# A change to a kernel

A Trainium2 kernel in raw Bass. Each change is traced through the code before it is run; then its result is given, and at the end why.

## The inputs

From the reference program:

~~~python
D_MODEL = 1024
BATCH = 1
SEQ = 256
DEPTH = 2
GRID_W = 64
CTX_LEN = 256
N_MIXERS = 4
ALPHA = (2 * DEPTH) ** 0.25
BETA = (8 * DEPTH) ** -0.25
LN_EPS = 1e-5
SHORT_CONV = 3
MOD_CHUNKS = 6
HY_ORDER = 2
HY_BANDS = 8
HY_EMB = 1 + 2 * HY_BANDS
HY_FILTER_W = 64
HY_TARGET = 1e-2
HY_FAST = 0.3
HY_SLOW = 1.5
RW_HEAD = 64
RW_HEADS = D_MODEL // RW_HEAD
RW_DECAY_LORA = 64
RW_AAA_LORA = 64
RW_GATE_LORA = 160
RW_GN_EPS = 64e-5
SSD_INNER = 2 * D_MODEL
SSD_HEAD = 64
SSD_HEADS = SSD_INNER // SSD_HEAD
SSD_STATE = 128
SSD_GROUPS = 4
SSD_CHUNK = 64
GDN_HEAD = 128
GDN_QK_HEADS = D_MODEL // GDN_HEAD
GDN_V_HEADS = 2 * GDN_QK_HEADS
GDN_CHUNK = 64
FFN_DENSE = 2816
N_EXPERTS = 8
TOP_K = 2
FFN_EXPERT = 3584
F32 = jnp.float32
kernel_name = 'hybrid_hyena_rwkv7_ssd_gdn_moe_trunk'
~~~

The reference program's inputs, by name, type and shape:

~~~text
x: float32 [1, 256, 1024]
c: float32 [1, 1024]
ctx: float32 [1, 256, 1024]
c_ctx: float32 [1024]
mod_w: float32 [2, 1024, 6144]
mod_b: float32 [2, 6144]
ln_g: float32 [2, 2, 1024]
ln_b: float32 [2, 2, 1024]
hy_w_in: float32 [1024, 3072]
hy_b_in: float32 [3072]
hy_conv_w: float32 [3, 3072]
hy_conv_b: float32 [3072]
hy_f_w1: float32 [17, 64]
hy_f_b1: float32 [64]
hy_f_w2: float32 [64, 64]
hy_f_b2: float32 [64]
hy_f_freq: float32 [2, 64]
hy_f_w3: float32 [64, 4096]
hy_decay: float32 [4, 1024]
hy_skip: float32 [2, 1024]
hy_w_out: float32 [1024, 1024]
hy_b_out: float32 [1024]
rw_mu: float32 [6, 1024]
rw_w_rkv: float32 [3, 1024, 1024]
rw_w0: float32 [2, 1024]
rw_w1: float32 [2, 1024, 64]
rw_w2: float32 [2, 64, 1024]
rw_a0: float32 [2, 1024]
rw_a1: float32 [2, 1024, 64]
rw_a2: float32 [2, 64, 1024]
rw_g1: float32 [1024, 160]
rw_g2: float32 [160, 1024]
rw_k_k: float32 [1024]
rw_k_a: float32 [1024]
rw_r_k: float32 [16, 64]
rw_lnx_g: float32 [1024]
rw_lnx_b: float32 [1024]
rw_w_out: float32 [1024, 1024]
ssd_w_in: float32 [1024, 5184]
ssd_conv_w: float32 [3, 3072]
ssd_conv_b: float32 [3072]
ssd_dt_bias: float32 [2, 32]
ssd_A_log: float32 [2, 32]
ssd_d_skip: float32 [32]
ssd_norm_g: float32 [2048]
ssd_w_out: float32 [2048, 1024]
gdn_w_in: float32 [1024, 6208]
gdn_conv_w: float32 [3, 4096]
gdn_dt_bias: float32 [2, 16]
gdn_A_log: float32 [2, 16]
gdn_norm_g: float32 [128]
gdn_w_out: float32 [2048, 1024]
ffn_w13: float32 [1, 1024, 5632]
ffn_w2: float32 [1, 2816, 1024]
moe_router: float32 [1, 1024, 8]
moe_w13: float32 [1, 8, 1024, 7168]
moe_w2: float32 [1, 8, 3584, 1024]
~~~

## The kernel

This version passes the check below. Parts that the changes do not touch are left out, as marked.

~~~python
from contextlib import ExitStack
import math
import numpy as np
import concourse.bass as bass
from concourse import mybir
F32 = mybir.dt.float32
F32R = mybir.dt.float32r
I32 = mybir.dt.int32
U32 = mybir.dt.uint32
ALU = mybir.AluOpType
ACT = mybir.ActivationFunctionType
AXX = mybir.AxisListType.X
P = 128
D = 1024
KT = D // P
SEQ = 256
T = 2 * SEQ
# ... lines 18 to 60 left out
def constants():
    f64 = np.float64
    i = np.arange(P)
    ident = np.eye(P)
    mean = np.full((P, P), 1.0 / D)
    same_head = (i[:, None] // HN == i[None, :] // HN).astype(f64)
    common = np.concatenate([ident, mean, same_head, same_head / HN, np.ones((P, P)),
# ... lines 68 to 154 left out
    last = EC - 1
# ... lines 156 to 168 left out
    return dict(expert_products=pe, expert_copies=act, expert_vectors=dve)
# ... lines 170 to 178 left out
        self.eng, self.sem, self.n = eng, sem, 0
# ... lines 180 to 226 left out
def build(nc, a, out, consts):
    ctx = ExitStack()
    with ctx, nc.allow_non_contiguous_dma(reason="a few short columns"):
        sems = {}
        def sem(name):
            if name not in sems:
                sems[name] = ctx.enter_context(nc.semaphore(name))
            return sems[name]
        arena = ctx.enter_context(nc.sbuf_tensor("arena", [P, ARENA], F32))
        bank = [ctx.enter_context(nc.psum_tensor(f"bank{i}", [P, 512], F32)) for i in range(8)]
# ... lines 237 to 257 left out
        before, slot_no = common[:, 5 * P + N_EXP:6 * P + N_EXP], common[:, 6 * P + N_EXP:]
        ident, meanm, heads1, heads64, ones = (common[:, P * j:P * (j + 1)] for j in range(5))
# ... lines 260 to 267 left out
        XT = sb(KT, T)
# ... lines 269 to 307 left out
        SQ = sb(KT, T)
# ... lines 309 to 368 left out
        last = mark()
# ... lines 370 to 378 left out
        XTOK = sb(2, D)
# ... lines 380 to 383 left out
        most = sb(1)
        passes = sb(1).bitcast(I32)
# ... lines 386 to 390 left out
        diag = XT[:, :, 0:P]
# ... lines 392 to 408 left out
        pickT = split("pick_turned", mark() + 2 * D, 2, P)
# ... lines 410 to 414 left out
        slot_share = sb(8)
# ... lines 416 to 450 left out
        def settle(eng):
            eng.sem_inc(sem("settled"), 1)
# ... lines 453 to 465 left out
        def skip_to(eng, steps, name, item, done=None):
# ... lines 467 to 469 left out
            eng.sem_inc(sem(steps), names.index(name) - first)
# ... lines 471 to 475 left out
        def _(sp):
# ... lines 477 to 548 left out
            with sp.Fori(0, n_passes) as p:
# ... lines 550 to 563 left out
                sp.wait_ge(sem("routed"), 2)
                sp.reg_load(n_passes, passes[0:1, 0:1])
# ... lines 566 to 570 left out
        def _(pe):
# ... lines 572 to 577 left out
            for j, n in enumerate(ROW_FILL):
                last = pe.transpose(bank[0][:, j * P:j * P + n], rows[0:n, j, :], ident[0:n, 0:n])
# ... lines 580 to 595 left out
            def mod_turn(layer):
                pe.wait_ge(sem("mod_taken"), 6 * (layer + 1))
                picked = ident.rearrange("p (g r) -> p g r", r=32)[:, :, 0:2]
# ... lines 599 to 606 left out
            for n in range(2):
# ... lines 608 to 632 left out
                for o in range(8):
                    c, f, half = o // 4, o // 2 % 2, o % 2
                    if o >= 4:
                        pe.wait_ge(sem("spectrum_taken"), 8 * n + o - 3)
                    for tt in range(2):
                        last = pe.matmul(bank[o % 4][:, :], fwd[:, tt, c * SEQ + f * P:c * SEQ + (f + 1) * P],
                                         kcs[:, c, tt, half * 512:half * 512 + 512], start=(tt == 0), stop=(tt == 1))
                    last.then_inc(sem("spectrum_full"), 1)
                if n == 0:
                    pe.wait_ge(sem("window"), 8)
                    for k in range(KT):
                        if k >= 2:
                            pe.wait_ge(sem("x_taken"), k - 1)
                        for t in range(NB):
                            last = pe.transpose(bank[4 + k % 2][:, t * P:(t + 1) * P], xin[:, t, k * P:(k + 1) * P], ident)
                        last.then_inc(sem("x_turned"), 1)
            mod_turn(0)
# ... lines 650 to 661 stand in the diff
                pe.wait_ge(sem("conv_done"), m + 1)
                if m >= 2:
                    pe.wait_ge(sem("v_taken"), m - 1)
                for t in range(NB):
                    last = pe.transpose(bank[4 + m % 2][:, t * P:(t + 1) * P], cv[m % 2][:, t * P:(t + 1) * P], ident)
                last.then_inc(sem("v_turned"), 1)
            for m in range(24):
                if m % 2 == 0:
                    s = rg.loaded_slot()
                if m >= 4:
                    pe.wait_ge(sem("proj_taken"), m - 3)
                w = ring[s].rearrange("p (k n) -> p k n", n=256)[:, :, (m % 2) * P:(m % 2 + 1) * P]
                for k in range(KT):
                    last = pe.matmul(bank[m % 4][:, :], w[:, k, :], UT[:, k, :], start=(k == 0), stop=(k == KT - 1))
                last.then_inc(sem("proj_full"), 1)
                if 1 <= m <= KT:
                    turn_v(m - 1)
# ... lines 679 to 708 left out
            def turn_z(g):
                half, s = g // 2, g % 2
                pe.wait_ge(sem("long_taken"), 4 * (g + 2))
                for tt in range(2):
                    for ct in range(4):
                        last = pe.transpose(bank[6 + tt][:, ct * P:(ct + 1) * P],
                                            X1[:, 4 * half + ct, s * SEQ + tt * P:s * SEQ + tt * P + P], ident)
# ... lines 716 to 734 left out
            pe.matmul(bank[ln_banks(1)[0]][:, :], meanm, SQ[:, 4, :], start=True, stop=False)
            pe.wait_ge(sem("residual_done"), 8)
            pe.matmul(bank[ln_banks(1)[0]][:, :], meanm, XT[:, KT - 1, :], start=False, stop=True)\
                .then_inc(sem("ln_mean"), 1)
            ln_var(1)
            def hidden(f):
# ... lines 741 to 743 left out
                pe.wait_ge(sem("hidden_taken"), f + 1)
# ... lines 745 to 756 left out
            pe.wait_ge(sem("hidden_taken"), FT + 2)
# ... lines 758 to 773 left out
            for j in range(3):
                pe.wait_ge(sem("mean_sum"), 6 + j + 1)
                pe.matmul(b, meanm, SQ[:, 4 + j, :], start=(j == 0), stop=False)
            for k in (6, 7):
                pe.wait_ge(sem("residual_done"), 8 + k + 1)
                last = pe.matmul(b, meanm, XT[:, k, :], start=False, stop=(k == 7))
            last.then_inc(sem("ln_mean"), 1)
            ln_var(2)
            pe.sem_inc(sem("pair_products"), len(STEPS["pair_products"]))
            pe.sem_inc(sem("ahead_products"), len(STEPS["ahead_products"]))
# ... lines 784 to 792 left out
            def lora_gate():
                pe.wait_ge(sem("xm_ready"), 4 * KT)
                for r0, r1 in ((0, P), (P, GATE_LORA)):
                    b = bank[2 + r0 // P]
                    for k in range(KT):
                        last = pe.matmul(b[0:r1 - r0, 0:SEQ], lg1[:, k, r0:r1], XM[:, k, 0:SEQ], start=(k == 0),
                                         stop=(k == KT - 1))
                last.then_inc(sem("lora_full"), 1)
            pe.wait_ge(sem("ld_table1"), 32)
            mm = pe.matmul
            def turn(b, src):
                for t in range(NB):
                    last = pe.transpose(bank[b][:, t * P:(t + 1) * P], src[:, t * P:(t + 1) * P], ident)
# ... lines 806 to 1049 left out
                    ahead_queries(i + 1, range(0, 4))
                else:
                    out_products(16, 19)
                step(pe, "pair_copies", "out_copy", i)
                mm(bank[4][:, 0:SEQ], heads64, YF, start=True, stop=True)\
                    .then_inc(sem("pair_products"), one("pair_products", "mean_sum"))
                if more:
                    ahead_queries(i + 1, range(4, KT))
                else:
                    out_products(19, 23)
                step(pe, "pair_copies", "square", i)
                mm(bank[5][:, 0:SEQ], heads64, YS, start=True, stop=True)\
                    .then_inc(sem("pair_products"), one("pair_products", "var_sum"))
                if more:
                    ahead_gate(i + 1)
                else:
                    out_products(23, OUT_TILES)
# ... lines 1067 to 1076 stand in the diff
                ahead_values(0, [k])
            pe.wait_ge(sem("xm_ready"), 6 * KT)
            ahead_queries(0, range(KT))
            pe.wait_ge(sem("lora_taken"), 4)
            ahead_gate(0)
            for i in range(KT - 1):
                pair(i, True)
            pair(KT - 1, False)
            pe.wait_ge(sem("pair_done"), 2)
            pe.sem_inc(sem("expert_products"), len(STEPS["expert_products"]))
            def mean3(n):
                pe.wait_ge(sem("residual_done"), 16 + n + 1)
                return pe.matmul(bank[ln_banks(3)[0]][:, 0:SEQ], meanm, XT[:, OUT_ORDER[n], seg[1]], start=(n == 0),
                                 stop=(n == KT - 1))
            for n, m in enumerate(OUT_ORDER):
                if n >= 4:
                    mean3(n - 4)
# ... lines 1094 to 1098 left out
            for k in range(KT):
                pe.wait_ge(sem("ln_square"), 16 + k + 1)
                last = pe.matmul(bank[ln_banks(3)[1]][:, 0:SEQ], meanm, SQ[:, k, 0:SEQ], start=(k == 0), stop=(k == KT - 1))
            last.then_inc(sem("ln_var"), 1)
            pe.wait_ge(sem("diag_ready"), 1)
            for half in range(2):
                last = pe.matmul(bank[half][:, :], ones, diag[:, 4 * half:4 * half + 4, :], start=True, stop=True)
            last.then_inc(sem("row_full"), 1)
            pe.wait_ge(sem("ld_router"), 16)
            for k in range(KT):
                pe.wait_ge(sem("u_ready"), 3 + k)
                last = pe.matmul(bank[4][0:N_EXP, 0:SEQ], rt_w[:, k, :], UT[:, k, seg[1]], start=(k == 0), stop=(k == KT - 1))
            last.then_inc(sem("logits_full"), 1)
            for tt in range(2):
                for k in range(KT):
                    last = pe.transpose(bank[(6, 7, 2, 3)[2 * tt + k // 4]][:, (k % 4) * P:(k % 4) * P + P],
                                        UT[:, k, SEQ + tt * P:SEQ + tt * P + P], ident)
                if tt == 0:
                    last.then_inc(sem("tok_full"), 1)
                    pe.wait_ge(sem("logits_turned"), 1)
                    for t in range(2):
                        turned = pe.transpose(bank[5][:, t * N_EXP:(t + 1) * N_EXP], logit_t[0:N_EXP, t * P:(t + 1) * P],
# ... lines 1121 to 1126 stand in the diff
            pe.matmul(places[:, 8:16], ones, chosen[:, 0, :], start=True, stop=False)
            pe.matmul(places[:, 8:16], before, chosen[:, 1, :], start=False, stop=True)
            pe.matmul(places[:, 16:24], ones, chosen[:, 0, :], start=True, stop=False)
            pe.matmul(places[:, 16:24], ones, chosen[:, 1, :], start=False, stop=True).then_inc(sem("places_full"), 1)
            def gather(b0):
                for k in range(KT):
                    for tt in range(2):
                        last = pe.matmul(bank[b0 + k // 4][:, (k % 4) * P:(k % 4) * P + P],
                                         UTOK[:, tt, k * P:(k + 1) * P], pick[:, tt, :], start=(tt == 0), stop=(tt == 1))
                return last
            def hidden_products(kind, c, item):
                b0 = 0 if kind == "gate" else 2
                for n in range(PIECES):
                    step(pe, "expert_vectors", f"low_{kind}{c}_{n}", item)
                    s = LOADS.index((kind, c, n // 2)) % ERN
                    wh, wl = high_piece(kind, n), piece(kind, low[s], n // 2, n % 2)
                    for kk in range(2):
# ... lines 1144 to 1149 left out
                    last.then_inc(sem("expert_products"), 1)
            def turn_hidden(c, item):
                step(pe, "expert_vectors", f"h{c}", item)
                for f in range(EF):
                    last = pe.transpose(bank[6 + f // 4][:, (f % 4) * P:(f % 4) * P + P], HTOK[:, f * P:f * P + P], ident)
                spare = bank[7][:, 3 * P:4 * P]
                if c < 2:
                    last = pe.transpose(spare, pick[:, c, :], ident)
# ... lines 1158 to 1161 left out
                last.then_inc(sem("expert_products"), 1)
            def down_products(c, item):
                step(pe, "expert_vectors", f"hidden_low{c}", item)
                for n in range(PIECES):
                    step(pe, "expert_vectors", f"low_down{c}_{n}", item)
                    half, i_ = n // 2, n % 2
                    s = LOADS.index(("down", c, half)) % ERN
                    wh, wl = high_piece("down", n), piece("down", low[s], half, i_)
                    for f in range(4 * i_, EF if i_ else 4):
                        for x, w_ in ((HTH, wh), (HTH, wl), (HTL, wh)):
                            last = pe.matmul(bank[4 + half][:, :], x[:, f, :], w_[:, f - 4 * i_, :],
                                             start=(c == 0 and f == 0 and x is HTH and w_ is wh),
                                             stop=(c == EC - 1 and f == EF - 1 and x is HTL))
                    last.then_inc(sem("expert_products"), 1)
            def spread(item):
                step(pe, "expert_vectors", "yg_low", item)
                for o in range(4):
                    tt, half = divmod(o, 2)
# ... lines 1180 to 1195 stand in the diff
            with pe.Fori(0, n_passes) as p:
                with pe.Fori(0, N_EXP) as e:
                    item = p * N_EXP + e
                    for c in range(EC):
                        if c == 0:
                            step(pe, "expert_vectors", "xg_low", item)
                        else:
                            step(pe, "expert_copies", f"silu{c - 1}", item)
                        hidden_products("gate", c, item)
                        if c == 0:
                            spread(item)
                            step(pe, "expert_vectors", f"h{EC - 1}", item - 1)
                        else:
                            if c == 1:
                                step(pe, "expert_vectors", "added3", item)
                            turn_hidden(c - 1, item)
                        hidden_products("up", c, item)
# ... lines 1213 to 1218 left out
                    gather(0).then_inc(sem("expert_products"), 1)
# ... lines 1220 to 1223 left out
        def _(act):
# ... lines 1225 to 1247 left out
            def take_mod(layer, ch):
                act.wait_ge(sem("mod_full"), 24 * layer + 4 * ch + 4)
                act.copy(mod_rows[layer][:, ch, :], bank[6 + ch % 2][:, 0:256]).then_inc(sem("mod_taken"), 1)
            for n in range(2):
# ... lines 1252 to 1262 left out
                for o in range(8):
                    act.wait_ge(sem("spectrum_full"), 8 * n + o + 1)
                    c, f, half = o // 4, o // 2 % 2, o % 2
                    act.copy(KSP[:, 4 * n + 2 * c + f, half * 512:half * 512 + 512], bank[o % 4][:, :])\
                        .then_inc(sem("spectrum_taken"), 1)
                if n == 0:
                    for k in range(KT):
                        act.wait_ge(pe_x, k + 1)
                        act.copy(XT[:, k, :], bank[4 + k % 2][:, :]).then_inc(sem("x_taken"), 1)
            def ready_log():
                act.activation(eps[:, 4:5], eps[:, 0:1], ACT.Ln)
            def ln_squares(n):
                for j in range(4):
                    act.wait_ge(sem("ln_centred"), 8 * (n - 1) + 2 * j + 2)
                    act.activation(SQ[:, 2 * j:2 * j + 2, :], XT[:, 2 * j:2 * j + 2, :], ACT.Square)\
                        .then_inc(sem("ln_square"), 2)
# ... lines 1279 to 1284 left out
            for m in range(24):
# ... lines 1286 to 1290 left out
                if 1 <= m <= KT:
                    act.wait_ge(sem("v_turned"), m)
                    act.copy(ZT[:, :, (m - 1) * P:m * P], bank[4 + (m - 1) % 2][:, :].rearrange("p (t c) -> p t c", t=NB))\
# ... lines 1294 to 1296 left out
            for g in range(4):
                half, s = g // 2, g % 2
                for tt in range(2):
                    act.wait_ge(sem("z_turned"), 2 * g + tt + 1)
                    act.copy(ZT[:, 2 * s + tt, half * 512:half * 512 + 512], bank[6 + tt][:, :]).then_inc(sem("z_taken"), 1)
            rw = Ring(act, w_loaded)
            rw.n = ffn_start
            def upper(f):
                s = rw.loaded_slot()
                act.wait_ge(up_loaded[s], rw.it16 + 16 * ((rw.n - 1 - ffn_start) // RN + 1))
                if not isinstance(f, int) or f >= 2:
                    act.wait_ge(sem("hidden_taken"), f + 1)
                act.copy(WH[s % 2], ring[s].rearrange("p (c n) -> p c n", n=P)).then_inc(sem("ffn_high"), 1)
# ... lines 1310 to 1315 left out
            for j in range(4):
                act.wait_ge(sem("ln_scaled"), 2 * j + 2)
                for k in (2 * j, 2 * j + 1):
                    for s in range(2):
                        last = act.activation(UH[k // 4][:, k % 4, seg[s]], XT[:, k, seg[s]], ACT.Identity,
                                              bias=per_stream(fold_shift[0], k, s), scale=per_stream(fold_scale[0], k, s))
                last.then_inc(sem("u_high"), 1)
            def silu(f, j):
                act.wait_ge(sem("hidden_full"), f + 1)
                act.wait_ge(sem("sil_free"), f + 1)
# ... lines 1326 to 1328 left out
            for c in range(FT // 2):
                s = rw.loaded_slot()
                act.wait_ge(sem("hidden_full"), FT + c - 1)
                act.copy(WH[s % 2], ring[s].rearrange("p (c n) -> p c n", n=P)).then_inc(sem("ffn_high"), 1)
                act.wait_ge(sem("hidden_mult"), 2 * c + 2)
                act.copy(HH[c % 2], H[:, 2 * c:2 * c + 2, :]).then_inc(sem("ffn_high"), 1)
# ... lines 1335 to 1344 left out
            for j in range(4):
                act.wait_ge(sem("ln_scaled"), 8 + 2 * j + 2)
                for k in (2 * j, 2 * j + 1):
                    for s in range(2):
                        last = act.activation(UP[:, k, s, 1:SEQ + 1], XT[:, k, seg[s]], ACT.Identity,
# ... lines 1350 to 1361 left out
            act.copy(HA, bank[1][:, :]).then_inc(sem("lora_taken"), 1)
# ... lines 1363 to 1366 left out
            def lora_gate():
                act.wait_ge(sem("lora_full"), 3)
                act.activation(G1a, bank[2][:, 0:SEQ], ACT.Sigmoid).then_inc(sem("lora_taken"), 1)
                act.activation(G1b[0:32, :], bank[3][0:32, 0:SEQ], ACT.Sigmoid).then_inc(sem("lora_taken"), 1)
            def ahead_keys(j):
                step(act, "ahead_products", "keys", j)
                act.copy(Kf, bank[4][:, :]).then_inc(sem("ahead_copies"), one("ahead_copies", "key_copy"))
# ... lines 1374 to 1398 left out
            def ahead_values(j):
                step(act, "ahead_products", "values", j)
                act.copy(Vf, bank[6][:, :]).then_inc(sem("ahead_copies"), one("ahead_copies", "value_copy"))
            def ahead_queries(j):
                step(act, "ahead_products", "queries", j)
                act.copy(Rf, bank[7][:, 0:SEQ]).then_inc(sem("ahead_copies"), one("ahead_copies", "query_copy"))
            def ahead_gate(j):
                step(act, "ahead_products", "gate", j)
                act.copy(Gn, bank[6][:, 0:SEQ]).then_inc(sem("ahead_copies"), one("ahead_copies", "gate"))
            def pair(i, more):
                def first_copy(lv, h):
                    step(act, "pair_products", f"first_{lv}_{h}", i)
                    act.copy(YP[h].rearrange("p x c -> p (x c)"), bank[h][:, :])\
                        .then_inc(sem("pair_copies"), one("pair_copies", f"first_copy_{lv}_{h}"))
                def z_copy(h):
                    step(act, "pair_products", f"z_{h}", i)
                    act.copy(Q[:, 2 * h:2 * h + 2, :, C:P].rearrange("p d b c -> p (d b) c"),
                             bank[6 + h][:, :].rearrange("p (x c) -> p x c", c=C))\
                        .then_inc(sem("pair_copies"), one("pair_copies", f"z_copy_{h}"))
                for h in range(2):
                    step(act, "pair_vectors", f"joined_0_{h}", i)
                    act.copy(AB[h].rearrange("p x c -> p (x c)"), bank[h][:, :])\
                        .then_inc(sem("pair_copies"), one("pair_copies", f"score_copy_{h}"))
                for d in range(2):
                    step(act, "pair_products", f"a_turned_{d}", i)
                    act.copy(Q[:, d::2, :, 0:C], bank[6 + d][:, :].rearrange("p (b h c) -> p h b c", h=2, c=C))\
# ... lines 1425 to 1427 left out
                for d in range(2):
                    step(act, "pair_products", f"b_turned_{d}", i)
                    act.copy(Btok[d], b4(4 + d)).then_inc(sem("pair_copies"), one("pair_copies", f"b_copy_{d}"))
                first_copy(1, 0)
                step(act, "pair_products", "k_turned_0", i)
                act.copy(Ktok[0], b4(6)).then_inc(sem("pair_copies"), one("pair_copies", "k_copy_0"))
                first_copy(1, 1)
                step(act, "pair_products", "k_turned_1", i)
                act.copy(Ktok[1], b4(7)).then_inc(sem("pair_copies"), one("pair_copies", "k_copy_1"))
                step(act, "pair_products", "v_turned", i)
                act.copy(Vt, b4(5)).then_inc(sem("pair_copies"), one("pair_copies", "v_copy"))
# ... lines 1439 to 1450 left out
                for h in range(2):
                    for d in range(2):
                        step(act, "pair_products", f"wu_{h}{d}", i)
                        act.copy(Q[:, 2 * h + d, :, :], b4(h if d == 0 else 2 + h))\
# ... lines 1455 to 1460 left out
                for s_ in range(2):
                    last = act.copy(YF.rearrange("p (x c) -> p x c", c=C)[:, s_::2, :],
                                    bank[2 + s_][:, 0:2 * C].rearrange("p (x c) -> p x c", c=C))
                last.then_inc(sem("pair_copies"), one("pair_copies", "out_copy"))
                step(act, "pair_vectors", "centred", i)
                act.activation(YS, YN, ACT.Square).then_inc(sem("pair_copies"), one("pair_copies", "square"))
                if more:
                    ahead_queries(i + 1)
                step(act, "pair_products", "var_sum", i)
                act.activation(YS, bank[5][:, 0:SEQ], ACT.Ln, bias=eps[:, 1:2])\
                    .then_inc(sem("pair_copies"), one("pair_copies", "log_var"))
                step(act, "pair_copies", "log_var", i)
                act.activation(YS, YS, ACT.Exp, scale=-0.5).then_inc(sem("pair_copies"), one("pair_copies", "norm"))
                if more:
                    step(act, "pair_pool", "gate_copy", i)
                    ahead_gate(i + 1)
            act.sem_inc(sem("pair_copies"), len(STEPS["pair_copies"]))
            act.sem_inc(sem("ahead_copies"), len(STEPS["ahead_copies"]))
# ... lines 1479 to 1486 stand in the diff
            ahead_queries(0)
            ahead_gate(0)
            for i in range(KT - 1):
                pair(i, True)
            pair(KT - 1, False)
            ready_log()
            squares3 = SQ[:, :, 0:SEQ]
            for j in range(4):
                act.wait_ge(sem("ln_centred"), 16 + 2 * j + 2)
                act.activation(squares3[:, 2 * j:2 * j + 2, :], XT[:, 2 * j:2 * j + 2, seg[1]], ACT.Square)\
                    .then_inc(sem("ln_square"), 2)
            for name, row in (("ln_g", rowg), ("ln_b", rowb)):
                load("ld_last_rows", row, a[name][1, 1:2, :].partition_broadcast(P))
            ln_root(3, SEQ)
            act.wait_ge(sem("row_full"), 1)
            for half in range(2):
                act.copy(rowG[:, half * 512:half * 512 + 512], bank[half][:, :]).then_inc(sem("row_taken"), 1)
            for k in range(KT):
                act.wait_ge(sem("ln_scaled"), 16 + k + 1)
                act.activation(UT[:, k, seg[1]], XT[:, k, seg[1]], ACT.Identity, bias=mod_b[:, k:k + 1],
                               scale=mod_g[:, k:k + 1]).then_inc(sem("u_ready"), 1)
            for tt in range(2):
                act.wait_ge(sem("tok_full"), tt + 1)
                for h in range(2):
                    act.copy(UTOK[:, tt, h * 512:h * 512 + 512], bank[(6, 7, 2, 3)[2 * tt + h]][:, :])\
# ... lines 1512 to 1522 stand in the diff
                return last
            def hidden_high(c, item):
                step(act, "expert_products", f"turned{c}", item)
                if c < 2:
                    act.copy(pickT[:, c, :], bank[7][:, 3 * P:4 * P])
                for g, n in enumerate((4, EF - 4)):
                    last = act.copy(HTH[:, 4 * g:4 * g + n, :].rearrange("p a b -> p (a b)"), bank[6 + g][:, 0:n * P])
                last.then_inc(sem("expert_copies"), 1)
            def high_digits(kind, c, item, ns=range(PIECES)):
                for n in ns:
                    q = LOADS.index((kind, c, n // 2))
                    if n % 2 == 0:
                        act.wait_ge(sem(f"ew_loaded{q % ERN}"), 16 * len(LOADS) // ERN * item + 16 * (q // ERN + 1))
                    kind0, c0, half0 = LOADS[q - PIECES // 2]
                    step(act, "expert_products", f"{kind0}{c0}_{2 * half0 + n % 2}", item - (1 if q < PIECES // 2 else 0))
                    act.copy(high_piece(kind, n), piece(kind, ering[q % ERN], n // 2, n % 2))\
                        .then_inc(sem("expert_copies"), 1)
            def yield_high(item):
                step(act, "expert_products", f"down{EC - 1}_{PIECES - 1}", item - 1)
                for half in range(2):
                    last = act.activation(YGH[:, half, :], bank[4 + half][:, :], ACT.Copy, scale=slot_share[:, 0:1])
                last.then_inc(sem("expert_copies"), 1)
            act.sem_inc(sem("expert_copies"), len(STEPS["expert_copies"]))
            act.wait_ge(sem("routed"), 2)
            n_passes = act.value_load(passes[0:1, 0:1], min_val=1, max_val=2)
# ... lines 1548 to 1573 left out
            for tt in range(2):
                act.wait_ge(sem("fin_centred"), tt + 1)
                act.activation(XTOK[:, tt, :], OUT[:, tt, :], ACT.Square, accum_out=stat[:, tt, 1:2])\
# ... lines 1577 to 1581 left out
        def _(pool):
# ... lines 1583 to 1594 left out
            for k in range(KT):
                for s in range(2):
                    pool.tensor_scalar(XT[:, k, seg[s]], XT[:, k, seg[s]], float(ALPHA), per_stream(gate_bias, k, s),
# ... lines 1598 to 1610 left out
            for m in range(1, KT - 1):
# ... lines 1612 to 1614 left out
                pool.tensor_tensor(SQ[:, 4, :], XT[:, 0, :] if m == 1 else SQ[:, 4, :], XT[:, m, :], ALU.add)\
                    .then_inc(sem("mean_sum"), 1)
            for k in range(KT):
                pool.wait_ge(sem("u_low"), k // 2 + 1)
                pool.tensor_scalar(XT[:, k, :], XT[:, k, :], kept_scale[0][:, k:k + 1], kept_shift[0][:, k:k + 1],
                                   ALU.mult, ALU.add).then_inc(sem("x_scaled2"), 1)
            for j in range(3):
                pool.wait_ge(sem("residual_done"), 8 + 2 * j + 2)
                pool.tensor_tensor(SQ[:, 4 + j, :], XT[:, 2 * j, :], XT[:, 2 * j + 1, :], ALU.add)\
# ... lines 1624 to 1659 left out
            pool.sem_inc(sem("pair_finish"), len(STEPS["pair_finish"]))
            pool.sem_inc(sem("pair_pool"), len(STEPS["pair_pool"]) - 2)
            pool.sem_inc(sem("ahead_pool"), len(STEPS["ahead_pool"]))
# ... lines 1663 to 1672 left out
            for k in range(KT):
                pool.tensor_scalar(XT[:, k, seg[1]], XT[:, k, seg[1]], kept_scale[1][:, k:k + 1], kept_shift[1][:, k:k + 1],
                                   ALU.mult, ALU.add).then_inc(sem("x_scaled"), 1)
            pool.tensor_tensor(diag, ident.unsqueeze(1).to_broadcast([P, KT, P]),
                               modv[1][:, 5 * KT:6 * KT, 0:1].to_broadcast([P, KT, P]), ALU.mult)\
                .then_inc(sem("diag_ready"), 1)
            for k in range(KT):
                pool.wait_ge(sem("u_ready"), 3 + k)
                pool.tensor_scalar(XT[:, k, seg[1]], XT[:, k, seg[1]], col("ln_g", 2 * KT + k), col("ln_b", 2 * KT + k),
                                   ALU.mult, ALU.add).then_inc(sem("y_ready"), 1)
        @block.vector
        def _(dve):
# ... lines 1685 to 1691 left out
            magic = float(1.5 * 2 ** 23)
# ... lines 1693 to 1711 left out
            for n in range(2):
                for q in range(4):
# ... lines 1714 to 1729 left out
                    dve.sem_inc(sem("taps"), 1)
                    dve.sem_inc(sem("filter_taken"), 1)
# ... lines 1732 to 1746 left out
            def modulate(layer, first, streams=(0, 1)):
                for k in range(KT):
                    for s in streams:
                        last = dve.tensor_scalar(UT[:, k, seg[s]], XT[:, k, seg[s]], mv(layer, first + 1, k, s),
# ... lines 1751 to 1753 left out
            def fold(n, layer, first):
# ... lines 1755 to 1759 left out
                dve.tensor_scalar(kept_scale[n - 1], ln_row("ln_g", n), float(ALPHA), None, ALU.mult)
                dve.tensor_scalar(kept_shift[n - 1], ln_row("ln_b", n), float(ALPHA), None, ALU.mult)
                link(dve.tensor_tensor(fold_shift[n - 1], scale, b, ALU.mult))
                link(dve.tensor_tensor(fold_shift[n - 1], fold_shift[n - 1], shift, ALU.add))
            def residual(n, layer, gate, b0, banks):
                dve.wait_ge(sem(f"x_scaled{n}"), 16 if n == 1 else 8)
                for m in range(KT):
                    dve.wait_ge(sem("out_full"), 8 * (n - 1) + m + 1)
                    for s in range(2):
                        last = dve.scalar_tensor_tensor(out=XT[:, m, seg[s]], in0=bank[b0 + m % banks][:, seg[s]],
                                                        scalar=mv(layer, gate, m, s), in1=XT[:, m, seg[s]],
                                                        op0=ALU.mult, op1=ALU.add)
                    last.then_inc(sem("residual_done"), 1)
            def centre(n):
                dve.wait_ge(sem("ln_mean"), n)
                dve.wait_ge(sem("residual_done"), 8 * n)
                for j in range(4):
# ... lines 1777 to 1785 stand in the diff
                x = XT[:, 2 * j:2 * j + 2, :]
                dve.tensor_tensor(x, x, rstd.unsqueeze(1).to_broadcast([P, 2, T]), ALU.mult).then_inc(sem("ln_scaled"), 2)
            dve.wait_ge(sem("spectrum_full"), 16)
            modulate(0, 0)
            tile, first, n = ROWS["hy_b_out"]
            out_bias = vec[:, tile * P + first:tile * P + first + n]
            dve.tensor_tensor(gate_bias, modv[0][:, 2 * KT:3 * KT, :], out_bias.unsqueeze(2).to_broadcast([P, KT, 2]),
                              ALU.mult).then_inc(sem("folded"), 1)
            fold(1, 0, 3)
            tile, first, n = ROWS["rw_mu"]
            mu = vec[:, tile * P + first:tile * P + first + n]
            dve.tensor_scalar(mu_half, mu, 0.5, None, ALU.mult)
            dve.tensor_scalar(mu_rest, mu, -1.0, 1.0, ALU.mult, ALU.add)
            for p_ in pad:
                link(dve.memset(p_[:, :, 0:1], 0.0))
                link(dve.memset(p_[:, :, SEQ + 1:SEQ + 2], 0.0))
# ... lines 1802 to 1816 left out
            def products(g):
                n, half = g // 4, g // 2 % 2
                cs = slice(half * 512, half * 512 + 512)
                for f in range(2):
# ... lines 1821 to 1828 left out
                    dve.sem_inc(sem("bins_mult"), 1)
# ... lines 1830 to 1833 left out
                    dve.sem_inc(sem("bins_mult"), 1)
                    dve.sem_inc(sem("bins_taken"), 1)
# ... lines 1836 to 1841 left out
            def gating(g):
                n, half, s = g // 4, g // 2 % 2, g % 2
                X = [X1, X2][n]
                for ct in range(4):
                    dve.wait_ge(sem("long_full"), 4 * g + ct + 1)
                    x = X[:, 4 * half + ct, seg[s]].rearrange("p (t e) -> p e t", e=2)
                    dve.tensor_tensor(x, x, bank[4 + ct][:, 0:SEQ].rearrange("p (e t) -> p e t", e=2), ALU.mult)\
                        .then_inc(sem("long_taken"), 1)
            for g in range(8):
                products(g)
                real_sums(g)
                if g >= 1:
                    gating(g - 1)
            gating(7)
            residual(1, 0, 2, 0, 4)
            def lower(f, j):
                s = (ffn_start + j) % RN
                dve.wait_ge(sem("ffn_high"), f + 1)
# ... lines 1860 to 1865 stand in the diff
                dve.wait_ge(sem("ln_scaled"), 2 * j + 2)
                for k in (2 * j, 2 * j + 1):
                    for s in range(2):
                        last = dve.tensor_scalar(UT[:, k, seg[s]], XT[:, k, seg[s]], per_stream(fold_scale[0], k, s),
                                                 per_stream(fold_shift[0], k, s), ALU.mult, ALU.add)
                last.then_inc(sem("u_whole"), 1)
            def u_low(j):
                dve.wait_ge(sem("u_high"), j + 1)
                dve.wait_ge(sem("u_whole"), j + 1)
                g, c = j // 2, 2 * (j % 2)
                dve.tensor_tensor(UL[g][:, c:c + 2, :], UT[:, 2 * j:2 * j + 2, :], UH[g][:, c:c + 2, :].bitcast(F32),
                                  ALU.subtract).then_inc(sem("u_low"), 1)
            dve.wait_ge(sem("ln_rstd"), 1)
            scale_pair(0)
            scale_pair(1)
            turn_on(0)
            scale_pair(2)
            turn_on(1)
            u_low(0)
            scale_pair(3)
            turn_on(2)
            u_low(1)
# ... lines 1888 to 1895 stand in the diff
                                  bank[2 * ((ffn_start + j) % 2) + 1][:, :], ALU.mult).then_inc(sem("hidden_mult"), 1)
                dve.wait_ge(sem("hidden_mult"), f + 1)
                dve.sem_inc(sem("hidden_taken"), 1)
                dve.sem_inc(sem("sil_free"), 1)
            with_loop(dve, FT - 1, lambda f, j: (lower(f + 1, j + 1), hid(f, j)))
            hid(FT - 1, FT - 1)
            for c in range(FT // 2):
                s = (ffn_start + FT + c) % RN
                dve.wait_ge(sem("ffn_high"), FT + 2 * c + 1)
                dve.tensor_tensor(WL[s], ring[s].rearrange("p (c n) -> p c n", n=P), WH[s % 2].bitcast(F32),
                                  ALU.subtract).then_inc(sem("ffn_low"), 1)
                dve.wait_ge(sem("ffn_high"), FT + 2 * c + 2)
                dve.tensor_tensor(HL[c], H[:, 2 * c:2 * c + 2, :], HH[c % 2].bitcast(F32), ALU.subtract)\
                    .then_inc(sem("ffn_low"), 1)
            residual(2, 0, 5, 0, 8)
            link(dve.memset(UP[:, :, :, 0:1], 0.0))
            link(dve.memset(UP[:, :, :, SEQ + 1:SEQ + 2], 0.0))
# ... lines 1913 to 1946 left out
            dve.sem_inc(sem("pair_done"), 1)
# ... lines 1948 to 2099 left out
            dve.sem_inc(sem("pair_vectors"), len(STEPS["pair_vectors"]))
            dve.sem_inc(sem("ahead_vectors"), len(STEPS["ahead_vectors"]))
# ... lines 2102 to 2116 left out
            dve.sem_inc(sem("pair_done"), 1)
# ... lines 2118 to 2129 left out
            for n, m in enumerate(OUT_ORDER):
                dve.wait_ge(sem("out_full"), 16 + n + 1)
                dve.scalar_tensor_tensor(out=XT[:, m, seg[1]], in0=out_sum(m), scalar=mv(1, 2, m, 1), in1=XT[:, m, seg[1]],
# ... lines 2133 to 2135 left out
            for j in range(4):
                x = XT[:, 2 * j:2 * j + 2, seg[1]]
# ... lines 2138 to 2141 left out
            for j in range(4):
                x = XT[:, 2 * j:2 * j + 2, seg[1]]
                dve.tensor_tensor(x, x, rstd[:, 0:SEQ].unsqueeze(1).to_broadcast([P, 2, SEQ]), ALU.mult)\
                    .then_inc(sem("ln_scaled"), 2)
            dve.wait_ge(sem("logits_full"), 1)
            dve.tensor_copy(logit_t[0:N_EXP, :], bank[4][0:N_EXP, 0:SEQ]).then_inc(sem("logits_turned"), 1)
            dve.wait_ge(sem("logits_full"), 2)
            link(dve.tensor_copy(logit, bank[5][:, 0:16].rearrange("p (t e) -> p t e", t=2)))
            for tt in range(2):
                last = dve.max(mx[:, tt, :], logit[:, tt, :])
            link(last)
            for tt in range(2):
                last = dve.max_index(ix.rearrange("p (t e) -> p t e", t=2)[:, tt, :], mx[:, tt, :], logit[:, tt, :])
            link(last)
            link(dve.tensor_copy(ixf.rearrange("p t e -> p (t e)"), ix))
            for tt in range(2):
                last = dve.tensor_scalar(hot[:, tt, :], expert_no, ixf[:, tt, 0:1], None, ALU.is_equal)
            link(last)
            for tt in range(2):
                last = dve.scalar_tensor_tensor(out=chosen[:, tt, :], in0=expert_no, scalar=ixf[:, tt, 1:2],
                                                in1=hot[:, tt, :], op0=ALU.is_equal, op1=ALU.add)
            link(last)
            dve.sem_inc(sem("routed"), 1)
            dve.tensor_tensor(w12[:, :, 0:1], mx[:, :, 1:2], mx[:, :, 0:1], ALU.subtract).then_inc(sem("gap"), 1)
            dve.wait_ge(sem("places_full"), 1)
            link(dve.scalar_tensor_tensor(out=place, in0=bank[5][:, 16:32].rearrange("p (t e) -> p t e", t=2), scalar=1.0,
                                          in1=chosen, op0=ALU.add, op1=ALU.mult))
            for q in range(2):
                last = dve.tensor_scalar(slots[:, :, q * N_EXP:(q + 1) * N_EXP], place, 1.0 + q * P, None, ALU.subtract)
            link(last)
            def choose(item):
                for tt in range(2):
                    last = dve.tensor_scalar(pick[:, tt, :], slot_no, slots[:, tt, bass.ds(item, 1)], None, ALU.is_equal)
                return last
            def gathered_low():
                for g in range(2):
                    last = dve.tensor_tensor(XGL[:, 4 * g:4 * g + 4, :].rearrange("p a b -> p (a b)"), bank[g][:, :],
                                             XGH[:, 4 * g:4 * g + 4, :].bitcast(F32).rearrange("p a b -> p (a b)"),
                                             ALU.subtract)
                return last
            def low_digits(kind, c, item, ns=range(PIECES)):
                for n in ns:
                    s = LOADS.index((kind, c, n // 2)) % ERN
                    step(dve, "expert_copies", f"high_{kind}{c}_{n}", item)
# ... lines 2186 to 2188 left out
            def yield_low(item):
                step(dve, "expert_copies", "yg_high", item)
                for half in range(2):
                    last = dve.scalar_tensor_tensor(out=YGL[:, half, :], in0=bank[4 + half][:, :], scalar=slot_share[:, 0:1],
# ... lines 2193 to 2197 left out
                    step(dve, "expert_products", f"spread{o}", item)
                    sums = OUT[:, tt, half * 512:half * 512 + 512]
                    dve.tensor_tensor(sums, sums, bank[4 + o][:, :], ALU.add).then_inc(sem("expert_vectors"), 1)
            def hidden(c, item):
                step(dve, "expert_products", f"up{c}_{PIECES - 1}", item)
                step(dve, "expert_copies", f"silu{c}", item)
                for v in range(2):
                    last = dve.tensor_tensor(HTOK[:, v * EH:v * EH + EH], sil2[:, v * EH:v * EH + EH],
                                             bank[2 + v][:, 0:EH], ALU.mult)
                last.then_inc(sem("expert_vectors"), 1)
            def hidden_low(c, item):
                step(dve, "expert_copies", f"hidden_high{c}", item)
                for g, n in enumerate((4, EF - 4)):
                    last = dve.tensor_tensor(HTL[:, 4 * g:4 * g + n, :].rearrange("p a b -> p (a b)"),
                                             bank[6 + g][:, 0:n * P],
                                             HTH[:, 4 * g:4 * g + n, :].bitcast(F32).rearrange("p a b -> p (a b)"),
# ... lines 2214 to 2222 stand in the diff
            link(dve.tensor_tensor(w12[:, :, 3:4], w12[:, :, 2:3], w12[:, :, 1:2], ALU.mult))
            for tt in range(2):
                dve.tensor_scalar(comb[:, tt, :], expert_no, ixf[:, tt, 0:1], w12[:, tt, 2:3], ALU.is_equal, ALU.mult)
                last = dve.tensor_scalar(hot[:, tt, :], expert_no, ixf[:, tt, 1:2], w12[:, tt, 3:4], ALU.is_equal, ALU.mult)
            link(last)
            link(dve.tensor_tensor(comb, comb, hot, ALU.add))
# ... lines 2229 to 2235 stand in the diff
            with dve.Fori(0, n_passes) as p:
                with dve.Fori(0, N_EXP) as e:
                    item = p * N_EXP + e
                    for c in range(EC):
                        low_digits("gate", c, item, [0])
                        if c == 0:
                            step(dve, "expert_copies", "xg_high", item)
                            gathered_low().then_inc(sem("expert_vectors"), 1)
                        low_digits("gate", c, item, range(1, PIECES))
                        if c == 0:
                            yield_low(item)
                        if c == 1:
                            hidden(0, item)
                        low_digits("up", c, item)
                        if c == 0:
                            add_spread(item)
                        else:
                            hidden_low(c - 1, item)
                            if c == EC - 1:
                                step(dve, "expert_products", f"turned{c - 1}", item)
                                dve.tensor_copy(slot_share[:, 0:1], bank[7][:, bass.ds(3 * P + item, 1)])
# ... lines 2257 to 2268 left out
            for tt in range(2):
                o = OUT[:, tt, :]
                link(dve.tensor_tensor(o, o, rowG, ALU.mult))
                link(dve.scalar_tensor_tensor(out=o, in0=XTOK[:, tt, :], scalar=float(ALPHA), in1=o, op0=ALU.mult,
                                              op1=ALU.add))
                link(dve.tensor_reduce(stat[:, tt, 0:1], o, AXX, ALU.add))
# ... lines 2275 to 2304 left out
~~~

## The check

Each version is built for the chip and then run in the instruction-level simulator with its race detector on. The run must end, and the outputs must be finite and agree with the reference within bounds. A version can fail by a data race, a semaphore race, a deadlock, NaN or inf, wrong values, a read of memory that it has not written, or a refusal by the build. The simulator fills memory that was never written with NaN and refuses most reads of bytes that still belong to an earlier tile.

## Change 1, to the kernel above

~~~diff
--- before.py
+++ after.py
@@ -650,12 +650,12 @@
             pe.wait_ge(sem("spectrum_taken"), 16)
             def ln_var(n):
                 b = bank[ln_banks(n)[1]][:, :]
-                for k in range(4):
+                for k in range(2):
                     pe.wait_ge(sem("ln_square"), 8 * (n - 1) + k + 1)
                     pe.matmul(b, meanm, SQ[:, k, :], start=(k == 0), stop=False)
-                for j in range(2):
-                    pe.wait_ge(sem("square_pair"), 2 * (n - 1) + j + 1)
-                    last = pe.matmul(b, meanm, SQ[:, 4 + 2 * j, :], start=False, stop=(j == 1))
+                for j in range(1, 4):
+                    pe.wait_ge(sem("square_pair"), 3 * (n - 1) + j)
+                    last = pe.matmul(b, meanm, SQ[:, 2 * j, :], start=False, stop=(j == 3))
                 last.then_inc(sem("ln_var"), 1)
             pe.wait_ge(sem("u_ready"), 2)
             def turn_v(m):
@@ -1067,10 +1067,10 @@
             for k in range(KT):
                 pe.wait_ge(sem("xm_ready"), 2 * KT + k + 1)
                 ahead_keys(0, [k])
+            lora_gate()
             pe.wait_ge(sem("lora_taken"), 2)
             ahead_decay(0)
             ahead_rate(0)
-            lora_gate()
             ahead_key_sum(0)
             for k in range(KT):
                 pe.wait_ge(sem("xm_ready"), 4 * KT + k + 1)
@@ -1121,6 +1121,14 @@
                                               ident[0:N_EXP, 0:N_EXP])
                     turned.then_inc(sem("logits_full"), 1)
             last.then_inc(sem("tok_full"), 1)
+            def turn_y(tt, banks):
+                for k in range(KT):
+                    last = pe.transpose(bank[banks[k // 4]][:, (k % 4) * P:(k % 4) * P + P],
+                                        XT[:, k, SEQ + tt * P:SEQ + tt * P + P], ident)
+                last.then_inc(sem("tok_full"), 1)
+            pe.wait_ge(sem("row_taken"), 2)
+            pe.wait_ge(sem("y_ready"), KT)
+            turn_y(0, (0, 1))
             pe.wait_ge(sem("routed"), 1)
             places = bank[5][:, 16:40]
             pe.matmul(places[:, 0:8], before, chosen[:, 0, :], start=True, stop=True)
@@ -1180,16 +1188,11 @@
                     pe.matmul(bank[4 + o][:, :], pickT[:, tt, :], YGH[:, half, :], start=True, stop=False)
                     pe.matmul(bank[4 + o][:, :], pickT[:, tt, :], YGL[:, half, :], start=False, stop=True)\
                         .then_inc(sem("expert_products"), 1)
-            pe.wait_ge(sem("tok_taken"), 4)
-            pe.wait_ge(sem("row_taken"), 2)
+            pe.wait_ge(sem("tok_taken"), 2)
+            turn_y(1, (6, 7))
+            pe.wait_ge(sem("tok_taken"), 6)
             pe.wait_ge(sem("first_expert"), 1)
             gather(0).then_inc(sem("first_expert"), 1)
-            pe.wait_ge(sem("y_ready"), KT)
-            for tt in range(2):
-                for k in range(KT):
-                    last = pe.transpose(bank[(6, 7, 2, 3)[2 * tt + k // 4]][:, (k % 4) * P:(k % 4) * P + P],
-                                        XT[:, k, SEQ + tt * P:SEQ + tt * P + P], ident)
-            last.then_inc(sem("tok_full"), 1)
             pe.wait_ge(sem("routed"), 2)
             n_passes = pe.value_load(passes[0:1, 0:1], min_val=1, max_val=2)
             pe.wait_ge(sem("tok_taken"), 8)
@@ -1479,8 +1482,8 @@
             ahead_keys(0)
             for k in range(KT):
                 kept(XR, 0, k, 1)
+            lora_gate()
             ahead_rates(0)
-            lora_gate()
             ahead_key_log(0)
             ahead_exps(0)
             ahead_values(0)
@@ -1512,11 +1515,10 @@
                         .then_inc(sem("tok_taken"), 1)
             act.wait_ge(sem("gap"), 1)
             act.activation(w12[:, :, 1:2], w12[:, :, 0:1], ACT.Exp).then_inc(sem("gap_exp"), 1)
-            act.wait_ge(sem("tok_full"), 3)
             for tt in range(2):
+                act.wait_ge(sem("tok_full"), 3 + tt)
                 for h in range(2):
-                    act.copy(XTOK[:, tt, h * 512:h * 512 + 512], bank[(6, 7, 2, 3)[2 * tt + h]][:, :])\
-                        .then_inc(sem("tok_taken"), 1)
+                    act.copy(XTOK[:, tt, h * 512:h * 512 + 512], bank[6 * tt + h][:, :]).then_inc(sem("tok_taken"), 1)
             def copy_gathered():
                 for g in range(2):
                     last = act.copy(XGH[:, 4 * g:4 * g + 4, :].rearrange("p a b -> p (a b)"), bank[g][:, :])
@@ -1777,9 +1779,9 @@
                     x = XT[:, 2 * j:2 * j + 2, :]
                     dve.tensor_tensor(x, x, bank[ln_banks(n)[0]][:, :].unsqueeze(1).to_broadcast([P, 2, T]), ALU.subtract)\
                         .then_inc(sem("ln_centred"), 2)
-                for j in range(2):
-                    dve.wait_ge(sem("ln_square"), 8 * (n - 1) + 4 + 2 * j + 2)
-                    dve.tensor_tensor(SQ[:, 4 + 2 * j, :], SQ[:, 4 + 2 * j, :], SQ[:, 5 + 2 * j, :], ALU.add)\
+                for j in range(1, 4):
+                    dve.wait_ge(sem("ln_square"), 8 * (n - 1) + 2 * j + 2)
+                    dve.tensor_tensor(SQ[:, 2 * j, :], SQ[:, 2 * j, :], SQ[:, 2 * j + 1, :], ALU.add)\
                         .then_inc(sem("square_pair"), 1)
                 dve.wait_ge(sem("ln_centred"), 8 * n)
             def scale_pair(j):
@@ -1860,6 +1862,8 @@
                 dve.tensor_tensor(WL[s], ring[s].rearrange("p (c n) -> p c n", n=P), WH[s % 2].bitcast(F32),
                                   ALU.subtract).then_inc(sem("ffn_low"), 1)
             lower(0, 0)
+            dve.sem_inc(sem("hidden_taken"), 2)
+            dve.sem_inc(sem("sil_free"), 2)
             centre(1)
             fold(2, 1, 0)
             def turn_on(j):
@@ -1888,8 +1892,6 @@
             turn_on(3)
             u_low(2)
             u_low(3)
-            dve.sem_inc(sem("hidden_taken"), 2)
-            dve.sem_inc(sem("sil_free"), 2)
             def hid(f, j):
                 dve.wait_ge(sem("sil_ready"), f + 1)
                 dve.tensor_tensor(Hf[:, bass.ds(f * T, T)], sil[j % 2],
@@ -2214,9 +2216,10 @@
                                              ALU.subtract)
                 last.then_inc(sem("expert_vectors"), 1)
             choose(0).then_inc(sem("first_expert"), 1)
+            link(dve.tensor_reduce(most, bank[5][:, 32:40], AXX, ALU.max))
+            dve.tensor_scalar(passes, most, float(P), 1.0, ALU.is_gt, ALU.add).then_inc(sem("routed"), 1)
             dve.memset(slot_share, 0.0)
             dve.memset(pickT.bitcast(F32), 0.0)
-            link(dve.tensor_reduce(most, bank[5][:, 32:40], AXX, ALU.max))
             dve.wait_ge(sem("gap_exp"), 1)
             link(dve.tensor_scalar(w12[:, :, 0:1], w12[:, :, 1:2], 1.0, None, ALU.add))
             link(dve.reciprocal(w12[:, :, 2:3], w12[:, :, 0:1]))
@@ -2229,7 +2232,6 @@
             for q in range(2):
                 last = dve.tensor_copy(shares[:, :, q * N_EXP:(q + 1) * N_EXP], comb)
             link(last)
-            dve.tensor_scalar(passes, most, float(P), 1.0, ALU.is_gt, ALU.add).then_inc(sem("routed"), 1)
             dve.sem_inc(sem("expert_vectors"), len(STEPS["expert_vectors"]))
             dve.wait_ge(sem("routed"), 2)
             n_passes = dve.value_load(passes[0:1, 0:1], min_val=1, max_val=2)
~~~

### Trace

1. Hunks in order.
- PE `ln_var`: direct squares now k=0,1; pairs now SQ 2, 4, 6; waits on `square_pair` become 3(n-1)+j.
- PE: `lora_gate()` (banks 2, 3) moves ahead of `ahead_decay(0)` and `ahead_rate(0)`.
- PE: new `turn_y`; tt=0 goes to banks 0, 1 before `routed` 1, using `row_taken`, `y_ready`, `tok_full`.
- PE: before the gather, `tok_taken` 2, `turn_y(1, (6, 7))`, `tok_taken` 6; the old transposes into 6, 7, 2, 3 go.
- ACT: `lora_gate()` moves ahead of `ahead_rates(0)`.
- ACT: XTOK copies wait `tok_full` 3+tt and read bank `6 * tt + h`.
- DVE `centre`: three pair sums, j=1..3.
- DVE: `hidden_taken` +2 and `sil_free` +2 move from after `u_low(3)` to before `centre(1)`.
- DVE: the `most` reduction and `passes` with its `routed` increment move ahead of the memsets of `slot_share` and `pickT`.

2. Do the LN variance counts agree? For n=1, ACT posts `ln_square` 2, 4, 6, 8. DVE waits 2j+2 = 4, 6, 8 and adds SQ3 into SQ2, SQ5 into SQ4, SQ7 into SQ6, giving `square_pair` 1, 2, 3. PE reads SQ0 and SQ1 directly, then SQ2, SQ4, SQ6 at counts 1, 2, 3. All eight squares enter once. For n=2, DVE waits 12, 14, 16 and PE waits 4, 5, 6, and three increments were left from n=1. The `start` is on k=0 and the `stop` on j=3. The sum is complete.

3. Does the in-place add into SQ2 collide with a reader? PE no longer reads SQ2 or SQ3 before the pair sum, since its loop is `range(2)`. The Pool sums of the second LN, `SQ[:, 4 + j, :]`, wait `residual_done` 10 and up, which lies after the first variance was consumed through `ln_rstd`. Ordered.

4. `lora_gate` on PE: it waits `xm_ready` 4*KT = 32 and writes banks 2 and 3. ACT takes `lora_full` 3 and raises `lora_taken` from 2 to 4 on the same queue as the earlier increments. PE then waits 2, met whether or not the gate is taken. Could `ahead_decay(0)` overwrite bank 2 or 3 while ACT reads? Its bank is in left-out lines. In the old order the gate had no wait for ACT to drain decay or rate beyond `xm_ready`, which suggests other banks but does not prove it. Could there be a cycle? The ACT order still has `kept(XR, 0, k, 1)` before the gate, but the producer of `xm_ready` 25..32 is left out. No printed line gives a fault.

5. `turn_y(0, (0, 1))`: banks 0 and 1 held the `ones` x `diag` result, read by ACT into rowG with `row_taken` 1, 2. PE waits `row_taken` 2. XT is final at `y_ready` KT = 8, posted by Pool, which waits `u_ready` 3+k from ACT; ACT is not waiting on PE's later work there. `tok_full` goes 1, 2 (UTOK), 3, 4 (y), all from PE. No cycle: ACT's `gap` comes from DVE right after `routed` 1, which needs only logits.

6. `turn_y(1, (6, 7))`: banks 6 and 7 held UTOK tt=0, read under `tok_taken` 1, 2. The wait for 2 covers both. `gather(0)` then writes banks 0 and 1 and waits `tok_taken` 6, that is UTOK's four copies and XTOK tt=0's two, which read banks 0 and 1. For tt=1 ACT waits `tok_full` 4 and reads banks 6, 7 (6*1+h). PE waits `tok_taken` 8 before the loop. Everything closes, including banks 2 and 3, released at 4.

7. XTOK is written earlier than before. It is a new allocation after `last = mark()`, possibly over pair-phase space. The y values depend on the third LN's scale, hence on `residual_done` 24, after the pair phase. No live user appears in the printed lines.

8. `hidden_taken` +2 before `centre(1)`: can PE's `hidden(0)` touch banks 0..3 or UT too early? `residual(1, 0, 2, 0, 4)` read banks 0..3 on DVE, and `ln_mean` waits `residual_done` 8. The hidden products need UH, written by ACT after `ln_scaled` 2, which follows `centre(1)` and `ln_rstd`, so the LN banks are drained by then. This assumes PE waits for `u_high`, `u_whole` and `u_low`; lines 741 to 743 and 745 to 756 are left out. The per-pair increments of these semaphores fit such waits. For f=2, `upper` waits 3 = 2 + the first `hid`, as before. `silu(0)` waits `hidden_full` 1, so `sil` is not written before real products.

9. The `routed` hunk. The new DVE order is: `choose(0)` with `first_expert` 1; reduce `most`; `passes` with `routed` 2; `memset(slot_share, 0.0)`; `memset(pickT...)`; then the `gap_exp` work. Is `passes` itself sound? The reduction is linked, bank 5 columns 32:40 were completed under `places_full` 1, and the readers wait `routed` 2. Sound.

10. Who reads `slot_share` and `pickT` first? PE's `spread(0)` reads pickT after `yg_low` of item 0, an `expert_vectors` count above the prefill that DVE posts after the linked chain following the memsets. That closes. ACT's pickT write in `hidden_high` waits `turned0`, downstream of DVE `h0`. That closes too.

11. ACT's `yield_high(0)` reads `scale=slot_share[:, 0:1]`. Its only wait is `step(act, "expert_products", f"down{EC - 1}_...", item - 1)`; for item 0 this is met by PE's prefill `pe.sem_inc(sem("expert_products"), len(...))`, posted before the third LN. Formerly `routed` 2 came after the memset on DVE and several links, so ACT's `routed` wait ordered the read. Now `routed` 2 precedes the memset.

12. Does anything else on ACT's queue order it? `gap_exp` is ACT's own. The first gather depends on `first_expert` 1, from `choose(0)`, before the memset. `high_digits("gate", 0, 0)` waits `ew_loaded` and, for q < PIECES//2, item -1 products: prefill again. Of the products, only one of item 0 would help, such as `gate0_0`, which needs `low_gate0_0` from DVE. So the read is ordered only if `yield_high` comes after `high_up0` or the silu of c=0. ACT's loop, lines 1548 to 1573, is left out.

13. Where is it likely? DVE runs `yield_low(item)` straight after the gate low digits and before `up`, and PE runs `spread` straight after the gate products. The last gate high digits already wait for the last `down` piece of item-1, exactly what `yield_high` waits for. That places `yield_high` next to the gate digits, before any item-0 product is awaited. The DVE write and ACT read are then unordered. In time the memset would land first, so values would be right; the fault would be the missing order.

14. Weighing: the LN, transpose and gather changes close on printed waits. The moved LoRA gate and the early `hidden_taken` rest on unseen lines but look consistent. The moved `routed` increment removes the one visible order between `memset(slot_share)` and ACT's first `yield_high`. The forecast is a data race on `slot_share`, with doubt because ACT's loop order is unseen.

Verdict before the run: it fails with a data race (chance of passing: 36 in 100).

### Result

The version failed with a data race.

~~~text
RaceCondition: Single-core race (core 0)
READ(arena) without proper synchronization with prior op WRITE(arena) which is DVE instruction #1115, but this READ is only synchronized with DVE instructions through #1114.
Prior Instruction I-15380 : DVE Memset out=[dt.float32@arena_set+47464:[[53000, 128], [1, 8]]] mode=Const constant=0 
Current Instruction I-12264 : ACT Activation wait:S[expert_products]>=R[Activation_tmp_12259] out=[dt.float32r@yg_high_90_set:[[1024, 128], [1, 512]]] in=[dt.float32@bank4_set:[[512, 128], [1, 512]], 0, dt.float32@arena_set+47464:[[53000, 128], [1, 1]], 0] func=ActivationFunctionType.Copy 
~~~

## Trying a fix

Step 11 found this fault: the message's WRITE, DVE instruction #1115, is `dve.memset(slot_share, 0.0)`, eight columns wide; its READ, I-12264, is ACT's `yield_high` scale. ACT is synchronized only through #1114, likely `passes`. The memset must precede the `routed` increment; `pickT` needs no move.

~~~diff
--- before.py
+++ after.py
@@ -2217,7 +2217,7 @@
                 last.then_inc(sem("expert_vectors"), 1)
             choose(0).then_inc(sem("first_expert"), 1)
+            dve.memset(slot_share, 0.0)
             link(dve.tensor_reduce(most, bank[5][:, 32:40], AXX, ALU.max))
             dve.tensor_scalar(passes, most, float(P), 1.0, ALU.is_gt, ALU.add).then_inc(sem("routed"), 1)
-            dve.memset(slot_share, 0.0)
             dve.memset(pickT.bitcast(F32), 0.0)
             dve.wait_ge(sem("gap_exp"), 1)
~~~

The memset now stands before the linked reduction and before `routed` reaches 2, so ACT's wait for `routed` 2 covers it, as in the passing kernel. No count or space total changes. `pickT` stays late, but its readers wait for `expert_vectors` beyond the prefill. The remaining risk is a later fault in the expert loop or final rows that the first one hid; the earlier hunks had mostly run already, so a pass is likely. Chance of passing: 90 in 100.

The patched version passed the check.

The run confirms the order for `slot_share` and that the `pickT` memset may stay behind the `routed` increment; the patched version was not run on a chip. The patch cures the fault. It takes back the move for one memset only; the increment still stands ahead of the `pickT` memset and the `gap_exp` work. By the same rule a place between the reduction and `passes` would also do, but that was not run. The LN, LoRA and transpose hunks ran only together, so none is proven alone.

## Why change 1 failed

The deciding rule, from the error message, is that a read must be ordered after the write it depends on. Before change 1 the `routed` increment stood after the memsets and protected this read.

The Trainium skill's architecture overview says that engines run in parallel and that unsynchronized access to the same memory is a real hazard. The missing order is real on a chip too; whether the memset would ever land after ACT's read was not run.

The trace in hindsight. The forecast was right. Steps 11 to 13 decided it, and they hold. The result settles the doubt of steps 12 and 13 over the left-out ACT loop: no wait ahead of the read covers the memset. Step 13's placing of `yield_high` was an inference, and the result agrees with it; that the memset "would land first" on a chip is a guess, not run. Steps 4, 7 and 8 rested partly on left-out lines; the patched version keeps those edits and passes, so the check finds no fault in them. Step 10's closing of `pickT` stands: the patched version leaves that memset behind the increment and passes.

To carry over. When a semaphore increment moves up past other instructions on its engine, list every write and read it used to cover, and find the wait that still orders each later conflicting access after it. For the first loop item, check whether that wait is already met by a prefill that is not itself ordered after the access.
